# A change to a kernel

A Trainium2 kernel in raw Bass. Each change is traced through the code before it is run; then its result is given, and at the end why.

## The inputs

From the reference program:

~~~python
D_MODEL = 1024
BATCH = 1
SEQ = 256
DEPTH = 2
GRID_W = 64
CTX_LEN = 256
HEAD_DIM = 64
N_SLOTS = D_MODEL // HEAD_DIM
CONV_CH = D_MODEL // 2
CONV_W = 3
NA_HEADS = N_SLOTS // 2
NA_ROWS = 8
NA_COLS = 16
SWA_HEADS = N_SLOTS // 2
SWA_KV_HEADS = max(1, SWA_HEADS // 4)
SWA_WINDOW = 128
BLOCK = 128
DIFF_HEADS = N_SLOTS // 4
D_FF = 256 * math.ceil(8 * D_MODEL / 3 / 256)
N_EXPERTS = 8
TOP_K = 2
D_FF_EXPERT = D_FF // 2
ROPE_THETA = 10000.0
EPS = 1e-6
NEG = -1e30
N_EVEN = (DEPTH + 1) // 2
N_ODD = DEPTH // 2
NA_W = NA_HEADS * HEAD_DIM
EV_Q = 3 * CONV_CH + NA_W
EV_KV = 2 * NA_W
EV_OUT = CONV_CH + NA_W
C_Q = SWA_HEADS * HEAD_DIM
C_KV = SWA_KV_HEADS * HEAD_DIM
D_QK = DIFF_HEADS * 2 * HEAD_DIM
D_V = DIFF_HEADS * 2 * HEAD_DIM
OD_Q = C_Q + D_QK
OD_KV = 2 * C_KV + D_QK + D_V
OD_OUT = C_Q + D_V
NORM_EPS = 1e-6
D_FF_2 = 2816
CONV_CH_2 = 1024
CONV_WIDTH = 31
SSM_D_INNER = 1024
SSM_HEAD_DIM = 64
SSM_HEADS = SSM_D_INNER // SSM_HEAD_DIM
SSM_GROUPS = 2
def setup_inputs(seed=0):
    out = dict(first_inputs(seed))
    for name, value in second_inputs(seed + 1).items():
        if name != "x":
            out[name + "_2"] = value
    return out
def setup_inputs(seed=0):
    import zlib
    import numpy as np
    out = dict(_drawn_inputs(seed))
    spreads = {}
    factors = {'ev_q_g': 8.0,
     'ev_k_g': 8.0,
     'ev_rpb': 8.0,
     'od_cq_g': 8.0,
     'od_ck_g': 8.0,
     'od_sink': 8.0,
     'od_dq_g': 6.592,
     'od_dk_g': 3.808,
     'od_lam_q1': 2.892,
     'od_lam_k2': 4.086,
     'od_subln_g': 3.364,
     'conv_dw_b_2': 2.708,
     'conv_ln_b_2': 5.211,
     'ssm_conv_b_2': 3.173}
    for name, (base, spread) in spreads.items():
        noise = np.random.default_rng([zlib.crc32(name.encode()), seed]).standard_normal(out[name].shape)
        drawn = base * np.exp(spread * noise) if base else spread * noise
        out[name] = jnp.asarray(drawn.astype(out[name].dtype))
    for name, factor in factors.items():
        out[name] = (out[name] * factor).astype(out[name].dtype)
    return out
~~~

## The kernel

This version passes the check below. Parts that the changes do not touch are left out, as marked.

~~~python
from contextlib import ExitStack
import concourse.bass as bass
from concourse import mybir
import numpy as np
F32 = mybir.dt.float32
F32R = mybir.dt.float32r
ACT = mybir.ActivationFunctionType
ALU = mybir.AluOpType
AX = mybir.AxisListType
P = 128
TOK = 256
NT = TOK // P
D = 1024
KD = D // P
N = 512
HD = 64
RAWS = 4
EPS = 1e-6
LAM_INIT = 0.8 - 0.6 * float(np.exp(-0.3))
FF = 2816
FE = 1408
EXPERTS = 8
HYB = 4624
TAPS = 31
SSM_H = 16
STOP = 99
# ... lines 27 to 29 left out
        self.turn = None
        self.per = 0
    def at(self, ahead=0):
        if self.turn is None:
            return self.n + ahead
        return self.turn * self.per + (self.n + ahead)
# ... lines 36 to 39 left out
class Turns:
    def __init__(self, turn, times, counts):
        self.times = times
        self.start = [(c, c.n, per) for c, per in counts]
        for c, per in counts:
            c.turn, c.per = turn, per
    def end(self):
        for c, n, per in self.start:
            assert c.n == n + per, (c.n, n, per)
            c.turn, c.n = None, n + per * self.times
class Chain:
    def __init__(self, eng, sem, plan, key):
        self.eng, self.sem, self.plan, self.key, self.n = eng, sem, plan, key, 0
    def put(self, ins, name=None):
        ins.then_inc(self.sem, 1)
        self.n += 1
        for each in name if isinstance(name, tuple) else (name,):
            if each:
                self.plan["new"][each] = (self.key, self.n)
        return ins
    def link(self, ins, name=None):
        self.put(ins, name)
        self.eng.wait_ge(self.sem, self.n)
def constants():
    i = np.arange(P)
    ident = np.eye(P)
    upto = (i[:, None] <= i[None, :]) * 1.0
    after = (i[:, None] > i[None, :]) * 1.0
    pick = np.zeros((P, 2))
    pick[[0, 2, 4], 0] = 1
    pick[[1, 3, 4], 1] = 1
    lat = np.repeat(pick[:, 0:1], P, 1)
# ... lines 72 to 78 stand in the diff
    c0 = np.clip(col - 8, 0, 64 - 16)
    near = np.where((kcol >= c0[..., None]) & (kcol < c0[..., None] + 16), 0.0, -1e30)
# ... lines 81 to 96 left out
def program(nc, a, out, plan):
    plan["new"] = {}
    old = plan["old"]
    ctx = ExitStack()
    sems = {}
    def sem(name):
        if name not in sems:
            sems[name] = ctx.enter_context(nc.semaphore(name))
        return sems[name]
    def sb(name, shape, dt=F32):
        return ctx.enter_context(nc.sbuf_tensor(name, shape, dt))
# ... lines 108 to 110 left out
    raw = [sb(f"raw{i}", [P, 4, N]) for i in range(RAWS)]
    whi = [sb(f"whi{i}", [P, 2, N], F32R) for i in range(4)]
    wlo = [sb(f"wlo{i}", [P, 2, N], F32R) for i in range(4)]
    xhi = sb("xhi", [P, KD, TOK], F32R)
    xlo = sb("xlo", [P, KD, TOK], F32R)
# ... lines 116 to 126 stand in the diff
    ss = sb("ss", [P, 96])
    negm = sb("negm", [P, 64])
    den = sb("den", [P, 64])
    mhalf = sb("mhalf", [P, 96])
    seed = sb("seed", [P, 2])
    logits = sb("logits", [P, NT, EXPERTS])
    rank = sb("rank", [P, NT, EXPERTS])
    gate = sb("gate", [P, NT, EXPERTS])
    dtraw = sb("dtraw", [P, NT, SSM_H])
    ones = sb("ones", [P, P])
# ... lines 137 to 139 left out
    cmp = sb("cmp", [P, EXPERTS * EXPERTS])
    cmp2 = sb("cmp2", [P, EXPERTS * EXPERTS])
# ... lines 142 to 144 left out
    def region(prefix, **parts):
        inner = ExitStack()
        got = {}
        for name, (shape, dt) in parts.items():
            got[name] = inner.enter_context(nc.sbuf_tensor(f"{prefix}_{name}", shape, dt))
        inner.close()
        layouts.append(got)
        return got
# ... lines 153 to 165 left out
    R_G = region("g", p=([P, NT, HYB], F32), pad=([P, 12, TOK + 3], F32), xc=([P, 12, TOK], F32),
# ... lines 167 to 172 stand in the diff
                 one=([P, P], F32R))
    psum = [ctx.enter_context(nc.psum_tensor(f"bank{i}", [P, N], F32)) for i in range(8)]
    G, U, O, T = psum[0:2], psum[2:4], psum[4:6], psum[6:8]
# ... lines 176 to 198 left out
    class Load:
        def __init__(self, eng):
            self.eng, self.r = eng, Count()
        def unit(self, src, kt, n):
            slot = self.r.n % RAWS
            if self.r.n >= RAWS:
                self.eng.wait_ge(sem("w_lo"), twice(self.r, 2 - 2 * RAWS))
            to = raw[slot][:, 0:3:2, 0:n] if kt == 2 else raw[slot][:, 0:kt, 0:n]
            self.eng.dma_start(to, src).then_inc(sem(f"raw_in{slot}"), 16)
            self.r.n += 1
# ... lines 209 to 211 left out
    class Split:
        def __init__(self, eng, high):
            self.eng, self.high = eng, high
            self.r = Count()
# ... lines 216 to 227 stand in the diff
                    if self.r.turn is not None:
                        v = self.r.turn * (16 * self.r.per // RAWS) + v
# ... lines 230 to 254 stand in the diff
                self.r.n += 1
    class Use:
# ... lines 257 to 259 left out
        def unit(self, xh, xl, k0, kt, n, banks, start, stop):
# ... lines 261 to 263 left out
                self.eng.wait_ge(sem("w_lo"), twice(self.r, j + 1))
# ... lines 265 to 282 left out
    FFN_SEMS = ("silu_done", "product_ready", "turned", "turned_hi", "turned_lo", "y_done")
# ... lines 284 to 293 stand in the diff
    def load_ffn(ld, w1, w3, w2, f):
        ws = widths(f)
        def pair(c0, n):
            for w in (w1, w3):
                ld.columns(w, D, c0, n)
# ... lines 299 to 319 left out
        def counts(self, per, pairs, ys):
            c = [(self.s.r, per), (self.pairs, pairs), (self.ys, ys)]
            if isinstance(self.s, Split):
                c.append((self.s.used, per))
            return c
    class FfnPe(Ffn):
        def turn_over(self, n):
            self.eng.wait_ge(sem("product_ready"), self.pairs.at(0))
            self.eng.wait_ge(sem("turned_lo"), self.pairs.at(-1))
            for f in range(n // P):
                for t in range(NT):
                    c = (f % 2) * TOK + t * P
                    ins = nc.tensor.transpose(T[f // 2][:, c:c + P], hs[:, t, f * P:f * P + P], ident)
            ins.then_inc(sem("turned"), 1)
        def pair(self, n, former):
            self.eng.wait_ge(sem("silu_done"), self.pairs.at(0))
            self.s.unit(xhi, xlo, 0, 4, n, G, True, False)
            if former:
                self.turn_over(former)
            self.s.unit(xhi, xlo, 4, 4, n, G, False, True)
            self.eng.wait_ge(sem("product_ready"), self.pairs.at(0))
            self.eng.wait_ge(sem("y_done"), self.ys.at(0))
            self.s.unit(xhi, xlo, 0, 4, n, U, True, False)
            self.s.unit(xhi, xlo, 4, 4, n, U, False, True)
            self.pairs.n += 1
# ... lines 345 to 348 left out
                self.eng.wait_ge(sem("y_done"), self.ys.at(0))
                if c == 1:
                    self.eng.wait_ge(sem("product_ready"), self.pairs.at(0))
                for n, (k0, kt) in enumerate(spans(f // P)):
                    if c == 0:
                        self.eng.wait_ge(sem("turned_lo"), self.pairs.at(0 if k0 + kt > last_tile else -1))
# ... lines 355 to 358 left out
    class FfnAct(Ffn):
        def turned_hi(self, n, tile):
            def work():
                self.eng.wait_ge(sem("turned"), self.pairs.at(0))
                if not isinstance(tile, int):
                    self.eng.wait_ge(sem("turned"), 1)
                for b in range(0, n, TOK):
                    k = min(2, (n - b) // P)
                    at = slice(tile + b // P, tile + b // P + k) if isinstance(tile, int) \
                        else bass.ds(tile + b // P, k)
                    ins = nc.scalar.activation(hhi[:, at, :].rearrange("p k t -> p (k t)"),
                                               T[b // TOK][:, 0:k * TOK], ACT.Copy)
                ins.then_inc(sem("turned_hi"), 1)
            return work
        def pair(self, n, former, tile):
            def silu():
                self.eng.wait_ge(sem("product_ready"), self.pairs.at(0))
                for t in range(NT):
                    ins = nc.scalar.activation(sg[:, t, 0:n], G[t][:, 0:n], ACT.Silu)
                ins.then_inc(sem("silu_done"), 1)
            self.s.step(self.turned_hi(former, tile) if former else None)
            self.s.step(silu)
            self.s.step()
            self.s.step()
            self.pairs.n += 1
        def down(self, f, post=None):
            ws = widths(f)
            last = len(spans(f // P)) - 1
            for c, banks in enumerate((O, U)):
                for n, _ in enumerate(spans(f // P)):
                    self.s.step(self.turned_hi(ws[-1], (len(ws) - 1) * 4) if c == n == 0
                                else (lambda: post(c, banks)) if post and n == last else None)
            self.ys.n += 2
    class FfnDve(Ffn):
        def turned_lo(self, n, tile):
            def work():
                self.eng.wait_ge(sem("turned_hi"), self.pairs.at(0))
                for b in range(0, n, TOK):
                    k = min(2, (n - b) // P)
                    at = slice(tile + b // P, tile + b // P + k) if isinstance(tile, int) \
                        else bass.ds(tile + b // P, k)
                    flat = "p k t -> p (k t)"
                    ins = nc.vector.tensor_tensor(hlo[:, at, :].rearrange(flat), T[b // TOK][:, 0:k * TOK],
# ... lines 402 to 424 stand in the diff
                def half_of_y():
                    if post:
# ... lines 427 to 437 stand in the diff
                                else half_of_y if n == last else None)
            self.ys.n += 2
    def dense(side, post=None):
# ... lines 441 to 443 left out
        with side.eng.Fori(1, full) as i:
            turns = Turns(i - 1, full - 1, side.counts(PER_PAIR, 1, 0))
            side.pair(*((N, N) if pe else (N, N, (i - 1) * 4)))
            turns.end()
# ... lines 448 to 467 stand in the diff
            self.chain = Chain(eng, sem(f"{key}_done"), plan, key)
            self.put, self.link = self.chain.put, self.chain.link
            self.outs = Count()
        def after(self, *names):
            for name in names:
                if plan["dry"]:
                    continue
                key, n = old[name]
                self.eng.wait_ge(sem(f"{key}_done"), n)
    def project_load(ld, w, k, cols_, first=0, extra=None):
# ... lines 478 to 481 left out
    def project_pe(e, s, xs, cols_, tag, extra=None):
        for c in range(0, cols_, N):
            n = min(N, cols_ - c)
            if e.outs.n >= 3:
                e.eng.wait_ge(sem("out_done"), e.outs.n - 2)
# ... lines 487 to 495 left out
    def project_act(e, s, k, cols_, to, extra=None, post=None):
# ... lines 497 to 538 left out
    xf = y[:, :, :].rearrange("p t d -> p (t d)").rearrange("p (k c) -> p k c", k=KD)
# ... lines 540 to 542 left out
        pairs = [G, U, O]
# ... lines 544 to 546 left out
        banks = norm_banks(e, tag[:3] == "in_")
# ... lines 548 to 557 left out
    def norm_dve(e, src, tag, to=None):
# ... lines 559 to 572 left out
        banks = norm_banks(e, tag[:3] == "in_")
# ... lines 574 to 582 left out
                    e.put(ins, f"{tag}:xT{b}")
# ... lines 584 to 596 stand in the diff
        else:
            e.link(nc.vector.tensor_copy(seed[:, 1:2], seed[:, 0:1]))
# ... lines 599 to 605 stand in the diff
    srow, ssig, mr = (R_S[n] for n in ("srow", "ssig", "mr"))
# ... lines 607 to 610 left out
    def setup_pool(e):
# ... lines 612 to 614 left out
        for tile, row, src in prm_src:
            side_load(e, params[row:row + src.shape[0], tile, :], src, "params")
# ... lines 617 to 622 stand in the diff
        e.put(nc.tensor.transpose(psum[4][:, 0:16], srow[0:16, :], ident[0:16, 0:16]), "scol")
# ... lines 624 to 667 left out
        for g, part in enumerate((2, 5)):
# ... lines 669 to 672 left out
        bank = (G, U, O)[e.outs.n % 3][0]
        for k0 in (0, 4):
# ... lines 675 to 683 left out
        e.eng.wait_ge(sem("y_done"), ffn.ys.n)
        for _ in EARLY:
# ... lines 686 to 698 left out
        bank = (G, U, O)[e.outs.n % 3][0]
        part, c0 = c // 2, c * N % D
        to = {0: mr[0:4, c0:c0 + N], 1: mr[0:4, D + c0:D + c0 + N], 2: gates[0:4, 0, c0:c0 + N],
              3: late_rows[0:4, c0:c0 + N], 4: late_rows[0:4, D + c0:D + c0 + N],
              5: gates[0:4, 1, c0:c0 + N]}[part]
# ... lines 704 to 725 left out
        for _ in EARLY:
# ... lines 727 to 739 left out
    SC, PT = psum[0:2], psum[2:4]
# ... lines 741 to 743 left out
        last = len(items)
# ... lines 745 to 812 left out
    def over(col_ap, heads, width):
        return col_ap.rearrange("p (h o) -> p h o", o=1).broadcast_to([P, heads, width])
# ... lines 815 to 874 left out
        both = p_e[:, st, t, 1536:2560].rearrange("p (a h d) -> p a h d", a=2, d=HD)
# ... lines 876 to 974 left out
    def heads_out_act(e, tag, first=4, scale=1.0):
# ... lines 976 to 1044 left out
        part, c = src[:, t, hd * HD:(hd + n) * HD], root_at(src, t, hd)
        e.link(nc.vector.tensor_tensor(by_head(part), by_head(part), over(ss[:, c:c + n], n, HD), ALU.mult))
    def odd_gain_dve(e, src, hd, n, t, name=None):
        part, g0 = src[:, t, hd * HD:(hd + n) * HD], gain_at(src, hd)
# ... lines 1049 to 1051 left out
        part = src[:, t, hd * HD:(hd + n) * HD]
# ... lines 1053 to 1055 left out
        part = src[:, t, hd * HD:(hd + n) * HD]
# ... lines 1057 to 1123 left out
    def window_sinks_dve(e, base):
        e.eng.wait_ge(sem("exp_done"), base + 16)
        e.eng.wait_ge(sem("max_done"), base + 16)
# ... lines 1127 to 1134 left out
    def diff_out_dve(e, base):
        e.eng.wait_ge(sem("out_ready"), base + 16)
        e.eng.wait_ge(sem("exp_done"), base + 16)
# ... lines 1138 to 1153 left out
        e.after("subln:root")
# ... lines 1155 to 1182 stand in the diff
        e.link(nc.vector.tensor_tensor(vtop[:, 6:8], vtop[:, 4:6], vtop[:, 2:4], ALU.mult))
        for t in range(NT):
            e.link(nc.vector.tensor_scalar(gate[:, t, :], rank[:, t, :], 0.0, vtop[:, 4 + t:5 + t], ALU.is_equal,
                                           ALU.mult))
# ... lines 1187 to 1195 stand in the diff
                e.after(f"{tag}:y{c}")
            at = 84 + 2 * t + c
# ... lines 1198 to 1234 left out
    def conf_pool(e, dep):
# ... lines 1236 to 1242 stand in the diff
        if k % 2:
# ... lines 1244 to 1295 left out
        for half in range(2):
# ... lines 1297 to 1328 left out
        for pair in (DVE_TILES,):
# ... lines 1330 to 1345 left out
        for half in range(2):
# ... lines 1347 to 1387 left out
        e.link(nc.scalar.activation(ABS, ABS, ACT.Exp, scale=-1.0))
        e.link(nc.scalar.activation(ABS, ABS, ACT.Ln, bias=onec[:, 0:1]))
# ... lines 1390 to 1488 left out
        step = lambda ap: ap.rearrange("p (o h) -> p o h", o=1).broadcast_to([P, NT, SSM_H])
# ... lines 1490 to 1493 left out
        e.link(nc.vector.scalar_tensor_tensor(out=DT.rearrange("p t h -> p (t h)"), in0=DT.rearrange("p t h -> p (t h)"),
                                              scalar=0.0, in1=ABS.rearrange("p t h -> p (t h)"),
                                              op0=ALU.max, op1=ALU.add))
# ... lines 1497 to 1660 left out
    with ctx:
        block = ctx.enter_context(nc.Block())
        @block.sync
        def _(sp):
# ... lines 1665 to 1673 left out
            if on(3):
                mod_load(ld, 1, EARLY)
                for st, (n, first) in enumerate(((OW, 0), (OW - OQ, OQ))):
# ... lines 1677 to 1688 stand in the diff
                project_load(ld, a["hyb_w_out_2"][0], 2 * D, D)
# ... lines 1690 to 1699 left out
            if not plan["dry"]:
                key, n = old["final"]
                sp.wait_ge(sem("dve_done"), n)
            sp.dma_start(out[0].rearrange("(t p) d -> p t d", p=P), h[:, :, :]).then_inc(sem("stored"), 16)
            sp.wait_ge(sem("stored"), 16)
# ... lines 1705 to 1744 left out
        def _(act):
# ... lines 1746 to 1776 left out
            if on(3):
# ... lines 1778 to 1790 left out
                heads_out_act(e, "att_w", 0)
# ... lines 1792 to 1802 stand in the diff
                norm_act(e, h, "in_h", lambda k: gain_b2(0, 2)[:, k:k + 1], None, "ra0:h")
# ... lines 1804 to 1824 left out
        def _(dve):
# ... lines 1826 to 1858 left out
            if on(3):
# ... lines 1860 to 1868 left out
                e.eng.wait_ge(sem("out_done"), e.outs.n)
# ... lines 1870 to 1875 left out
                        cut_x(e, "cat_o", ((i - 4) // 2,), lambda b: f"att_w:oT{b}")
# ... lines 1877 to 1889 stand in the diff
                e.eng.wait_ge(sem("y_done"), f.ys.n)
# ... lines 1891 to 1894 left out
                e.eng.wait_ge(sem("out_done"), e.outs.n)
# ... lines 1896 to 1900 left out
            if on(6):
                for i, tag in enumerate(("a1", "b0")):
                    norm_dve(e, h, tag)
                    dense(f, lambda c, banks: post_gain_dve(e, "r" + tag, 2 + i, c, banks))
                    e.eng.wait_ge(sem("y_done"), f.ys.n)
# ... lines 1906 to 1919 left out
                e.eng.wait_ge(sem("y_done"), f.ys.n)
# ... lines 1921 to 1923 left out
        def _(pe):
# ... lines 1925 to 1927 left out
            pe.sem_inc(sem("turned"), 1)
# ... lines 1929 to 1954 left out
            if on(3):
# ... lines 1956 to 1966 left out
                project_pe(e, s, [(xhi, xlo, KD)], D, "out_o")
# ... lines 1968 to 1977 stand in the diff
                dense(f)
# ... lines 1979 to 1982 left out
                e.eng.wait_ge(sem("out_done"), e.outs.n)
# ... lines 1984 to 2010 left out
    rows, width = TOK // 64, 64
# ... lines 2012 to 2024 left out
    plan = {"old": {}, "dry": True, "stop": STOP}
    build(plan)
    plan = {"old": plan["new"], "dry": False, "stop": STOP}
# ... lines 2028 to 2030 left out
~~~

## The check

Each version is built for the chip and then run in the instruction-level simulator with its race detector on. The run must end, and the outputs must be finite and agree with the reference within bounds. A version can fail by a data race, a semaphore race, a deadlock, NaN or inf, wrong values, a read of memory that it has not written, or a refusal by the build. The simulator fills memory that was never written with NaN and refuses most reads of bytes that still belong to an earlier tile.

## Change 1, to the kernel above

~~~diff
--- before.py
+++ after.py
@@ -72,7 +72,8 @@
     ctx = np.repeat(pick[:, 1:2], P, 1)
     e = np.arange(EXPERTS)
     before = np.broadcast_to((e[None, :] < e[:, None]).reshape(1, -1) * 1.0, (P, EXPERTS * EXPERTS))
-    base = np.concatenate([ident, upto, after, lat, ctx, before, pick], 1)
+    iota = np.broadcast_to(np.arange(TOK + 1) * 1.0, (P, TOK + 1))
+    base = np.concatenate([ident, upto, after, lat, ctx, before, pick, iota], 1)
     tok = np.arange(TOK).reshape(NT, P).T
     key = np.arange(TOK)
     col, kcol = tok % 64, key % 64
@@ -116,11 +117,12 @@
     tmp = sb("tmp", [P, NT, D])
     gates = sb("gates", [P, 2, D])
     spad = sb("spad", [P, KD, P], F32R)
-    kb = sb("kb", [P, 5 * P + 64 + 2])
+    kb = sb("kb", [P, 5 * P + 64 + 2 + TOK + 1])
     ident, upto, after = kb[:, 0:P], kb[:, P:2 * P], kb[:, 2 * P:3 * P]
     pick_lat, pick_ctx = kb[:, 3 * P:4 * P], kb[:, 4 * P:5 * P]
     before = kb[:, 5 * P:5 * P + 64]
     pick = kb[:, 5 * P + 64:5 * P + 66]
+    from0, from1 = kb[:, 5 * P + 66:5 * P + 66 + TOK], kb[:, 5 * P + 67:5 * P + 67 + TOK]
     cols = sb("cols", [P, 5, P])
     mod = sb("mod", [P, 4, KD, 2])
     scal = sb("scal", [P, 2, KD, 2])
@@ -167,6 +169,13 @@
                  a1=([P, 2, 4, P], F32), dt=([P, 6, NT, SSM_H], F32), row=([P, 3, SSM_H], F32),
                  dec=([P, 2, SSM_H], F32))
     R_G2 = region("g2", p=([P, NT, HYB], F32), x2hi=([P, KD, TOK], F32R), x2lo=([P, KD, TOK], F32R))
+    FT = FE // P
+    R_M = region("m", hhi=([P, FT, TOK], F32R), hlo=([P, FT, TOK], F32R), xmhi=([P, NT, D], F32R),
+                 xmlo=([P, NT, D], F32R), ohi=([P, NT, D], F32R), olo=([P, NT, D], F32R),
+                 sel=([P, NT, TOK], F32R), selT=([P, 2, NT, TOK], F32R), mask=([P, NT, EXPERTS], F32),
+                 kept=([P, NT, EXPERTS], F32), turn=([P, EXPERTS], F32), order=([P, EXPERTS * EXPERTS], F32),
+                 slot=([P, NT, EXPERTS], F32), weight=([P, NT, EXPERTS], F32), share=([P, NT], F32),
+                 ids=([P, EXPERTS], mybir.dt.int32))
     QKV = 4608
     R_A = region("a", p=([P, NT, QKV], F32), qT=([P, 12, TOK], F32), kT=([P, 12, TOK], F32),
                  dist=([P, NT, TOK], F32R), dil=([P, 3, NT, TOK], F32R), slope=([P, 8, P], F32R),
@@ -216,12 +225,17 @@
             self.used = Count()
             self.total = old.get("units", (0, 10 ** 6))[1]
             self.beside, self.steps = None, 0
+            self.shapes, self.until = {}, None
         def with_(self, beside):
             self.beside, self.steps = beside, 0
         def half(self, j):
             if self.r.turn is None and self.r.n >= self.total:
                 return
             slot, s = self.r.n % RAWS, (2 * self.r.n + j) % 4
+            rows, n = 2, N
+            if self.r.turn is None and self.r.n in self.shapes:
+                rows, n = self.shapes[self.r.n][j], self.shapes[self.r.n][2]
+            part, whole = raw[slot][:, 2 * j:2 * j + rows, 0:n], whi[s][:, 0:rows, 0:n]
             if self.high:
                 if j == 0:
                     v = 16 * (self.r.n // RAWS + 1)
@@ -230,25 +244,27 @@
                     self.eng.wait_ge(sem(f"raw_in{slot}"), v)
                 if 2 * self.r.n + j >= 4:
                     self.eng.wait_ge(sem("w_used"), twice(self.r, j - 3))
-                nc.scalar.activation(whi[s][:, :, :], raw[slot][:, 2 * j:2 * j + 2, :], ACT.Copy)\
-                    .then_inc(sem("w_hi"), 1)
+                nc.scalar.activation(whole, part, ACT.Copy).then_inc(sem("w_hi"), 1)
             else:
                 self.eng.wait_ge(sem("w_hi"), twice(self.r, j + 1))
-                nc.vector.tensor_tensor(wlo[s][:, :, :], raw[slot][:, 2 * j:2 * j + 2, :],
-                                        whi[s][:, :, :].bitcast(F32), ALU.subtract)\
+                nc.vector.tensor_tensor(wlo[s][:, 0:rows, 0:n], part, whole.bitcast(F32), ALU.subtract)\
                     .then_inc(sem("w_lo"), 1)
         def step(self, between=None):
-            self.half(0)
+            ahead = self.until is None or self.r.n < self.until
+            if ahead:
+                self.half(0)
             self.used.n += 1
             if between:
                 self.eng.wait_ge(sem("w_used"), twice(self.used, 0))
                 between()
-            self.half(1)
-            self.r.n += 1
+            if ahead:
+                self.half(1)
+                self.r.n += 1
             if self.beside:
                 self.beside(self.steps)
                 self.steps += 1
         def first(self):
+            self.until = None
             for _ in range(2):
                 self.half(0)
                 self.half(1)
@@ -284,10 +300,9 @@
     def widths(f):
         return [N] * (f // N) + ([f % N] if f % N else [])
     def spans(k):
-        step = 3 if k == FE // P else 4
-        return [(k0, min(step, k - k0)) for k0 in range(0, k, step)]
-    PER_PAIR, PER_EXPERT = 4, 4 * len(widths(FE)) + 2 * len(spans(FE // P))
-    assert PER_EXPERT % RAWS == 0 and PER_PAIR % RAWS == 0
+        return [(k0, min(4, k - k0)) for k0 in range(0, k, 4)]
+    PER_PAIR = 4
+    assert PER_PAIR % RAWS == 0
     hs = tmp[:, :, N:2 * N]
     sg = tmp[:, :, 0:N]
     hhi, hlo = R_F["hhi"], R_F["hlo"]
@@ -402,23 +417,18 @@
                                                   hhi[:, at, :].bitcast(F32).rearrange(flat), ALU.subtract)
                 ins.then_inc(sem("turned_lo"), 1)
             return work
-        def pair(self, n, former, tile, gate_of=None):
+        def pair(self, n, former, tile):
             def product():
                 self.eng.wait_ge(sem("silu_done"), self.pairs.at(1))
                 for t in range(NT):
-                    if gate_of is None:
-                        ins = nc.vector.tensor_tensor(hs[:, t, 0:n], sg[:, t, 0:n], U[t][:, 0:n], ALU.mult)
-                    else:
-                        ins = nc.vector.scalar_tensor_tensor(
-                            out=hs[:, t, 0:n], in0=sg[:, t, 0:n], scalar=gate[:, t, bass.ds(gate_of, 1)],
-                            in1=U[t][:, 0:n], op0=ALU.mult, op1=ALU.mult)
+                    ins = nc.vector.tensor_tensor(hs[:, t, 0:n], sg[:, t, 0:n], U[t][:, 0:n], ALU.mult)
                 ins.then_inc(sem("product_ready"), 1)
             self.s.step(self.turned_lo(former, tile) if former else None)
             self.s.step()
             self.s.step()
             self.s.step(product)
             self.pairs.n += 1
-        def down(self, f, add, post=None):
+        def down(self, f, post=None):
             ws = widths(f)
             last = len(spans(f // P)) - 1
             for c, banks in enumerate((O, U)):
@@ -427,11 +437,7 @@
                         post(c, banks).then_inc(sem("y_done"), 1)
                         return
                     for t in range(NT):
-                        part = y[:, t, c * N:c * N + N]
-                        if add:
-                            ins = nc.vector.tensor_tensor(part, part, banks[t][:, :], ALU.add)
-                        else:
-                            ins = nc.vector.tensor_copy(part, banks[t][:, :])
+                        ins = nc.vector.tensor_copy(y[:, t, c * N:c * N + N], banks[t][:, :])
                     ins.then_inc(sem("y_done"), 1)
                 for n, _ in enumerate(spans(f // P)):
                     self.s.step(self.turned_lo(ws[-1], (len(ws) - 1) * 4) if c == n == 0
@@ -448,20 +454,8 @@
         side.pair(*((FF % N, N) if pe else (FF % N, N, (full - 1) * 4)))
         if pe:
             side.down(FF)
-        elif isinstance(side, FfnDve):
-            side.down(FF, False, post)
         else:
             side.down(FF, post)
-    def experts(side):
-        pe, dve = isinstance(side, FfnPe), isinstance(side, FfnDve)
-        with side.eng.Fori(0, EXPERTS) as e:
-            turns = Turns(e, EXPERTS, side.counts(PER_EXPERT, len(widths(FE)), 2))
-            former = None
-            for j, n in enumerate(widths(FE)):
-                side.pair(*((n, former) if pe else (n, former, 4 * (j - 1)) + ((e,) if dve else ())))
-                former = n
-            side.down(*((FE, True) if dve else (FE,)))
-            turns.end()
     class Engine:
         def __init__(self, eng, key):
             self.eng, self.key = eng, key
@@ -584,13 +578,14 @@
     def follow(e, s, tag, pairs=4):
         for b in range(pairs):
             s.needs[2 * b] = lambda b=b: e.after(f"{tag}:x{b}")
-    def resid_pe(e, tag, pick_, g, *deps):
+    GATES = (psum[6], psum[7])
+    def resid_pe(e, tag, pick_, g, *deps, banks=GATES):
         e.after(*deps)
         for c in range(2):
-            ins = nc.tensor.matmul(psum[6 + c][:, :], pick_[0:5, :], gates[0:5, g, c * N:c * N + N],
+            ins = nc.tensor.matmul(banks[c][:, :], pick_[0:5, :], gates[0:5, g, c * N:c * N + N],
                                    start=True, stop=True)
         e.put(ins, tag + ":gate")
-    def resid_dve(e, hh, tag, outs=None):
+    def resid_dve(e, hh, tag, outs=None, banks=GATES):
         e.after(tag + ":gate")
         if outs is not None:
             e.eng.wait_ge(sem("out_done"), outs)
@@ -599,7 +594,7 @@
         for t in range(NT):
             for c in range(2):
                 part = y[:, t, c * N:c * N + N]
-                e.put(nc.vector.tensor_tensor(part, part, psum[6 + c][:, :], ALU.mult))
+                e.put(nc.vector.tensor_tensor(part, part, banks[c][:, :], ALU.mult))
             e.eng.wait_ge(e.chain.sem, e.chain.n)
             e.link(nc.vector.tensor_tensor(hh[:, t, :], hh[:, t, :], y[:, t, :], ALU.add),
                    (f"{tag}:h{t}", tag + ":h"))
@@ -617,6 +612,7 @@
         for n, t in (("x", h), ("ctx", hc)):
             side_load(e, t[:, :, :], a[n][0].rearrange("(t p) d -> p t d", p=P), n)
         e.link(nc.gpsimd.memset(mhalf[:, :], -0.5), "mhalf")
+        e.link(nc.gpsimd.memset(ones[:, :], 1.0), "ones")
     def setup_pe(e):
         loaded(e, "base")
         loaded(e, "c", 2)
@@ -1155,28 +1151,77 @@
         for t in range(NT):
             e.link(nc.vector.tensor_tensor(heads(tmp[:, t, 0:N]), heads(tmp[:, t, 0:N]),
                                            over(ss[:, t * 4:t * 4 + 4], 4, P), ALU.mult), "att_d:o")
+    mhi, mlo, xmhi, xmlo, ohi, olo, sel, selT, mask, kept, turn, order, slot_of, weight, share, ids = R_M.values()
+    flatM = lambda ap: ap.rearrange("p k t -> p (k t)")
+    pairs8 = lambda ap: ap.rearrange("p (e j) -> p e j", j=EXPERTS)
+    def wide(i):
+        return 2 if i < 3 else 1
+    EXPERT_SPANS = spans(FT)
+    UNITS = [(2, 2, n) for n in widths(FE) for _ in range(PER_PAIR)] + \
+        [(min(2, kt), max(0, kt - 2), N) for _ in range(2) for _, kt in EXPERT_SPANS]
+    EXPERT_SHAPES = UNITS * EXPERTS
+    def expert_shapes(s, ahead):
+        for i, shape in enumerate(EXPERT_SHAPES):
+            s.shapes[s.used.n + ahead + i] = shape
+        s.until = s.used.n + ahead
+    def moe_norm_dve(e):
+        for t in range(NT):
+            e.after(f"moe:root{t}")
+            e.put(nc.vector.tensor_scalar(tmp[:, t, :], h[:, t, :], ss[:, t:t + 1], None, ALU.mult), f"moe:xn{t}")
     def router_pe(e):
+        e.after("moe:xf7")
         for t in range(NT):
             for k in range(KD):
                 ins = nc.tensor.matmul(psum[4 + t][:, 0:EXPERTS], xf[:, k, t * P:t * P + P],
                                        router[:, k * EXPERTS:(k + 1) * EXPERTS], start=k == 0, stop=k == KD - 1)
         e.put(ins, "logits")
+        for t in range(NT):
+            for k in range(KD):
+                ins = nc.tensor.transpose((G, T)[t][k // 4][:, k % 4 * P:k % 4 * P + P], xf[:, k, t * P:t * P + P],
+                                          ident)
+        e.put(ins, "rows_ps")
+        e.after("masks_moe", "ones")
+        at = lambda i: psum[4][:, 64 + 8 * i:72 + 8 * i]
+        nc.tensor.matmul(at(0), upto, mask[:, 0, :], start=True, stop=True)
+        nc.tensor.matmul(at(1), upto, mask[:, 1, :], start=True, stop=False)
+        nc.tensor.matmul(at(1), ones[:, :], mask[:, 0, :], start=False, stop=True)
+        nc.tensor.matmul(at(2), ones[:, :], mask[:, 0, :], start=True, stop=False)
+        e.put(nc.tensor.matmul(at(2), ones[:, :], mask[:, 1, :], start=False, stop=True), "counts")
+    def ranks_dve(e, of, to):
+        lj = of.rearrange("p (o j) -> p o j", o=1).broadcast_to([P, EXPERTS, EXPERTS])
+        le = over(of, EXPERTS, EXPERTS)
+        e.link(nc.vector.tensor_tensor(pairs8(cmp[:, :]), lj, le, ALU.is_gt))
+        e.link(nc.vector.tensor_tensor(pairs8(cmp2[:, :]), lj, le, ALU.is_equal))
+        e.link(nc.vector.tensor_tensor(cmp2[:, :], cmp2[:, :], before, ALU.mult))
+        e.link(nc.vector.tensor_tensor(cmp[:, :], cmp[:, :], cmp2[:, :], ALU.add))
+        e.link(nc.vector.tensor_reduce(to, pairs8(cmp[:, :]), AX.X, ALU.add))
+    def picked_dve(e, of, to):
+        e.link(nc.vector.tensor_tensor(pairs8(cmp[:, :]), pairs8(order[:, :]),
+                                       of.rearrange("p (o j) -> p o j", o=1).broadcast_to([P, EXPERTS, EXPERTS]),
+                                       ALU.mult))
+        e.link(nc.vector.tensor_reduce(to, pairs8(cmp[:, :]), AX.X, ALU.add))
     def router_dve(e):
         e.after("logits")
         for t in range(NT):
             e.link(nc.vector.tensor_copy(logits[:, t, :], psum[4 + t][:, 0:EXPERTS]))
-        e.link(nc.vector.memset(y[:, :, :], 0.0))
-        pairs = lambda ap: ap.rearrange("p (e j) -> p e j", j=EXPERTS)
+        for t in range(NT):
+            ranks_dve(e, logits[:, t, :], rank[:, t, :])
+            e.link(nc.vector.tensor_scalar(mask[:, t, :], rank[:, t, :], 1.5, None, ALU.is_lt), "masks_moe")
         for t in range(NT):
             e.link(nc.vector.max(top[:, t, :], logits[:, t, :]))
             e.link(nc.vector.tensor_tensor(vtop[:, t:t + 1], top[:, t, 1:2], top[:, t, 0:1], ALU.subtract), "gap")
-            lj = logits[:, t:t + 1, :].broadcast_to([P, EXPERTS, EXPERTS])
-            le = over(logits[:, t, :], EXPERTS, EXPERTS)
-            e.link(nc.vector.tensor_tensor(pairs(cmp[:, :]), lj, le, ALU.is_gt))
-            e.link(nc.vector.tensor_tensor(pairs(cmp2[:, :]), lj, le, ALU.is_equal))
-            e.link(nc.vector.tensor_tensor(cmp2[:, :], cmp2[:, :], before, ALU.mult))
-            e.link(nc.vector.tensor_tensor(cmp[:, :], cmp[:, :], cmp2[:, :], ALU.add))
-            e.link(nc.vector.tensor_reduce(rank[:, t, :], pairs(cmp[:, :]), AX.X, ALU.add))
+        e.after("counts")
+        e.link(nc.vector.tensor_copy(kept[:, 0, :], psum[4][:, 80:88]))
+        ranks_dve(e, kept[:, 0, :], turn[:, :])
+        e.link(nc.vector.tensor_tensor(pairs8(order[:, :]), over(from0[:, 0:EXPERTS], EXPERTS, EXPERTS),
+                                       turn[:, :].rearrange("p (o j) -> p o j", o=1)
+                                       .broadcast_to([P, EXPERTS, EXPERTS]), ALU.is_equal))
+        picked_dve(e, from0[:, 0:EXPERTS], kept[:, 1, :])
+        e.link(nc.vector.tensor_copy(ids[:, :], kept[:, 1, :]), "expert ids")
+        for t in range(NT):
+            e.link(nc.vector.tensor_tensor(mask[:, t, :], mask[:, t, :], psum[4][:, 64 + 8 * t:72 + 8 * t], ALU.mult))
+            picked_dve(e, mask[:, t, :], slot_of[:, t, :])
+        select_dve(e, 0)
         e.after("gap exp")
         e.link(nc.vector.tensor_scalar(vtop[:, 4:6], vtop[:, 2:4], 1.0, None, ALU.add))
         e.link(nc.vector.reciprocal(vtop[:, 4:6], vtop[:, 4:6]))
@@ -1187,9 +1232,251 @@
             e.link(nc.vector.tensor_scalar(cmp[:, 0:EXPERTS], rank[:, t, :], 1.0, vtop[:, 6 + t:7 + t],
                                            ALU.is_equal, ALU.mult))
             e.link(nc.vector.tensor_tensor(gate[:, t, :], gate[:, t, :], cmp[:, 0:EXPERTS], ALU.add))
+            picked_dve(e, gate[:, t, :], weight[:, t, :])
+        e.put(nc.vector.tensor_copy(seed[:, 1:2], seed[:, 0:1]), "weights0")
+        for t in range(NT):
+            e.after(f"rows_hi{t}")
+            for b in range(2):
+                rows = slice(b * N, b * N + N)
+                e.put(nc.vector.tensor_tensor(xmlo[:, t, rows], (G, T)[t][b][:, :], xmhi[:, t, rows].bitcast(F32),
+                                              ALU.subtract), "rows_lo")
     def router_act(e):
+        e.after("rows_ps")
+        for t in range(NT):
+            for b in range(2):
+                e.put(nc.scalar.activation(xmhi[:, t, b * N:b * N + N], (G, T)[t][b][:, :], ACT.Copy), f"rows_hi{t}")
         e.after("gap")
         e.link(nc.scalar.activation(vtop[:, 2:4], vtop[:, 0:2], ACT.Exp), "gap exp")
+    def select_dve(e, i):
+        n = wide(i) * P
+        for t in range(NT):
+            e.put(nc.vector.tensor_scalar(sel[:, t, 0:n], from1[:, 0:n], slot_of[:, t, i:i + 1], None, ALU.is_equal),
+                  f"sel{i}")
+    def select_pe(e, i):
+        e.after(f"sel{i}", "weights0")
+        for j in range(wide(i)):
+            for t in range(NT):
+                mine = sel[:, t, j * P:j * P + P].bitcast(F32)
+                nc.tensor.transpose(G[j][:, t * P:t * P + P], mine, ident)
+            for t in range(NT):
+                ins = nc.tensor.matmul(G[j][:, TOK:TOK + 1], sel[:, t, j * P:j * P + P].bitcast(F32),
+                                       weight[:, t, i:i + 1], start=t == 0, stop=t == NT - 1)
+        e.put(ins, f"sel_ps{i}")
+    def gather_pe(e, i, r):
+        n = wide(i) * P
+        for banks, rows in ((G, xmhi), (T, xmlo)):
+            for k in range(4):
+                at = k * n
+                for t in range(NT):
+                    ins = nc.tensor.matmul(banks[at // N][:, at % N:at % N + n],
+                                           rows[:, t, (4 * r + k) * P:(4 * r + k) * P + P], sel[:, t, 0:n],
+                                           start=t == 0, stop=t == NT - 1)
+        e.put(ins, f"moe_ps{i}{r}")
+    def gather_act(e, i, r):
+        w = wide(i)
+        e.after(f"moe_ps{i}{r}")
+        for banks, x_ in ((G, xhi), (T, xlo)):
+            for j in range(w):
+                k0, ks = 4 * r + 2 * j, 4 // w
+                e.put(nc.scalar.activation(x_[:, k0:k0 + ks, 0:w * P],
+                                           banks[j][:, :].rearrange("p (k t) -> p k t", k=ks), ACT.Copy), f"moe_x{i}{r}")
+    def select_act(e, i):
+        e.after(f"sel_ps{i}")
+        for j in range(wide(i)):
+            e.put(nc.scalar.activation(share[:, j:j + 1], G[j][:, TOK:TOK + 1], ACT.Copy))
+            e.put(nc.scalar.activation(selT[:, i % 2, j, :], G[j][:, 0:TOK], ACT.Copy), f"selT{i}")
+    def sum_banks(i):
+        return [O, T] if wide(i) == 2 else [(G[1], O[1]), (U[1], T[1])]
+    def scatter_pe(e, i):
+        w = wide(i)
+        e.after(f"selT{i}")
+        for c in range(2):
+            for t in range(NT):
+                bank = sum_banks(i)[c][t]
+                for j in range(w):
+                    for part in (ohi, olo):
+                        first = j == 0 and part is ohi and (w == 2 or i == 3)
+                        last = j == w - 1 and part is olo and (w == 2 or i == EXPERTS - 1)
+                        ins = nc.tensor.matmul(bank[:, :], selT[:, i % 2, j, t * P:t * P + P],
+                                               part[:, j, c * N:c * N + N], start=first, stop=last)
+        e.put(ins, f"scattered{i}")
+    def added_dve(e, i):
+        e.after(f"scattered{i}")
+        for c in range(2):
+            for t in range(NT):
+                part = y[:, t, c * N:c * N + N]
+                bank = sum_banks(i)[c][t]
+                if i == 0:
+                    e.put(nc.vector.tensor_copy(part, bank[:, :]), f"added{i}")
+                else:
+                    e.put(nc.vector.tensor_tensor(part, part, bank[:, :], ALU.add), f"added{i}")
+    def experts_pe(e, f):
+        s = f.s
+        def turn_over(i, n):
+            w = wide(i)
+            e.eng.wait_ge(sem("product_ready"), f.pairs.at(0))
+            e.eng.wait_ge(sem("turned_lo"), f.pairs.at(-1))
+            for q in range(n // P):
+                for t in range(w):
+                    c = q * w * P + t * P
+                    ins = nc.tensor.transpose(T[c // N][:, c % N:c % N + P], hs[:, t, q * P:q * P + P], ident)
+            ins.then_inc(sem("turned"), 1)
+        e.after("rows_lo")
+        select_pe(e, 0)
+        e.after("selT0")
+        gather_pe(e, 0, 0)
+        e.after("moe_x00")
+        gather_pe(e, 0, 1)
+        for i in range(EXPERTS):
+            w = wide(i)
+            former = None
+            for j, n in enumerate(widths(FE)):
+                e.eng.wait_ge(sem("silu_done"), f.pairs.at(0))
+                if j == 0:
+                    e.after(f"moe_x{i}0")
+                s.unit(xhi, xlo, 0, 4, n, G[:w], True, False)
+                if j == 0:
+                    e.after(f"moe_x{i}1")
+                    if i:
+                        e.eng.wait_ge(sem("y_done"), f.ys.at(0))
+                        scatter_pe(e, i - 1)
+                else:
+                    if j == 1 and 1 <= i <= 3:
+                        e.after(f"added{i - 1}")
+                    turn_over(i, former)
+                s.unit(xhi, xlo, 4, 4, n, G[:w], False, True)
+                e.eng.wait_ge(sem("product_ready"), f.pairs.at(0))
+                e.eng.wait_ge(sem("y_done"), f.ys.at(0))
+                s.unit(xhi, xlo, 0, 4, n, U[:w], True, False)
+                s.unit(xhi, xlo, 4, 4, n, U[:w], False, True)
+                f.pairs.n += 1
+                former = n
+            last_tile = (len(widths(FE)) - 1) * 4
+            for c, banks in enumerate((O, U)):
+                e.eng.wait_ge(sem("y_done"), f.ys.at(0))
+                if c == 1:
+                    e.eng.wait_ge(sem("product_ready"), f.pairs.at(0))
+                for u, (k0, kt) in enumerate(EXPERT_SPANS):
+                    if c == 0:
+                        e.eng.wait_ge(sem("turned_lo"), f.pairs.at(0 if k0 + kt > last_tile else -1))
+                    s.unit(mhi, mlo, k0, kt, N, banks[:w], u == 0, k0 + kt == FT)
+                    if c == 0 and u == 0:
+                        turn_over(i, former)
+                        if i + 1 < EXPERTS:
+                            e.eng.wait_ge(sem("silu_done"), f.pairs.at(0))
+                            select_pe(e, i + 1)
+                    if i + 1 < EXPERTS and c == 0 and u == 2:
+                        e.after(f"selT{i + 1}")
+                        gather_pe(e, i + 1, 0)
+                    if i + 1 < EXPERTS and c == 1 and u == 1:
+                        e.after(f"moe_x{i + 1}0")
+                        gather_pe(e, i + 1, 1)
+            f.ys.n += 2
+        e.eng.wait_ge(sem("y_done"), f.ys.at(0))
+        scatter_pe(e, EXPERTS - 1)
+    def turned_views(i, n, tile):
+        w = wide(i)
+        for b in range(0, n * w, N):
+            k = min(N, n * w - b) // (w * P)
+            at = tile + b // (w * P)
+            yield mhi[:, at:at + k, 0:w * P], mlo[:, at:at + k, 0:w * P], \
+                T[b // N][:, 0:k * w * P].rearrange("p (k t) -> p k t", k=k)
+    def experts_act(e, f):
+        s = f.s
+        def turned_hi(i, n, tile):
+            def work():
+                e.eng.wait_ge(sem("turned"), f.pairs.at(0))
+                for hi_, _, bank in turned_views(i, n, tile):
+                    ins = nc.scalar.activation(hi_, bank, ACT.Copy)
+                ins.then_inc(sem("turned_hi"), 1)
+            return work
+        select_act(e, 0)
+        gather_act(e, 0, 0)
+        gather_act(e, 0, 1)
+        s.first()
+        for i in range(EXPERTS):
+            w = wide(i)
+            former = None
+            for j, n in enumerate(widths(FE)):
+                def silu():
+                    e.eng.wait_ge(sem("product_ready"), f.pairs.at(0))
+                    for t in range(w):
+                        ins = nc.scalar.activation(sg[:, t, 0:n], G[t][:, 0:n], ACT.Silu)
+                    ins.then_inc(sem("silu_done"), 1)
+                s.step(turned_hi(i, former, (j - 1) * 4) if former else None)
+                s.step(silu)
+                s.step()
+                s.step()
+                f.pairs.n += 1
+                former = n
+            def out_hi(c, banks):
+                for t in range(w):
+                    e.put(nc.scalar.activation(ohi[:, t, c * N:c * N + N], banks[t][:, :], ACT.Copy), f"ohi{i}{c}")
+            def turned_and_selected():
+                turned_hi(i, former, (len(widths(FE)) - 1) * 4)()
+                if i + 1 < EXPERTS:
+                    select_act(e, i + 1)
+            s.step(turned_and_selected)
+            s.step()
+            s.step(lambda: out_hi(0, O))
+            if i + 1 < EXPERTS:
+                gather_act(e, i + 1, 0)
+            s.step()
+            s.step()
+            if i + 1 < EXPERTS:
+                gather_act(e, i + 1, 1)
+            s.step(lambda: out_hi(1, U))
+            f.ys.n += 2
+    def experts_dve(e, f):
+        s = f.s
+        def turned_lo(i, n, tile):
+            def work():
+                e.eng.wait_ge(sem("turned_hi"), f.pairs.at(0))
+                for hi_, lo_, bank in turned_views(i, n, tile):
+                    ins = nc.vector.tensor_tensor(lo_, bank, hi_.bitcast(F32), ALU.subtract)
+                ins.then_inc(sem("turned_lo"), 1)
+            return work
+        s.first()
+        for i in range(EXPERTS):
+            w = wide(i)
+            former = None
+            for j, n in enumerate(widths(FE)):
+                def product():
+                    e.eng.wait_ge(sem("silu_done"), f.pairs.at(1))
+                    if j == 0:
+                        e.after(f"selT{i}")
+                    for t in range(w):
+                        ins = nc.vector.scalar_tensor_tensor(out=hs[:, t, 0:n], in0=sg[:, t, 0:n],
+                                                             scalar=share[:, t:t + 1], in1=U[t][:, 0:n],
+                                                             op0=ALU.mult, op1=ALU.mult)
+                    ins.then_inc(sem("product_ready"), 1)
+                    if j == 0 and i + 1 < EXPERTS:
+                        select_dve(e, i + 1)
+                s.step(turned_lo(i, former, (j - 1) * 4) if former else None)
+                s.step((lambda: added_dve(e, i - 1)) if j == 0 and 1 <= i <= 3 else None)
+                s.step()
+                s.step(product)
+                f.pairs.n += 1
+                former = n
+            def out_lo(c, banks):
+                e.after(f"ohi{i}{c}")
+                for t in range(w):
+                    ins = nc.vector.tensor_tensor(olo[:, t, c * N:c * N + N], banks[t][:, :],
+                                                  ohi[:, t, c * N:c * N + N].bitcast(F32), ALU.subtract)
+                ins.then_inc(sem("y_done"), 1)
+            s.step(turned_lo(i, former, (len(widths(FE)) - 1) * 4))
+            s.step()
+            s.step(lambda: out_lo(0, O))
+            s.step()
+            s.step()
+            s.step(lambda: out_lo(1, U))
+            f.ys.n += 2
+        e.after(f"scattered{EXPERTS - 1}")
+        for c in range(2):
+            for t in range(NT):
+                part = y[:, t, c * N:c * N + N]
+                e.put(nc.vector.tensor_tensor(part, part, sum_banks(EXPERTS - 1)[c][t][:, :], ALU.add))
+        e.eng.wait_ge(e.chain.sem, e.chain.n)
     def post_sums_act(e, tag, c, banks):
         for t in range(NT):
             if t == 1:
@@ -1236,7 +1523,6 @@
         e.after(dep)
         side_load(e, xhead[:, :, :], a["hyb_w_in_2"][0, :, HYB - SSM_H:HYB].rearrange("(k p) e -> p k e", p=P), "xhead")
         e.link(nc.gpsimd.memset(hpad[:, :, 0:TAPS - 1], 0.0), "hpad zero")
-        e.link(nc.gpsimd.memset(ones[:, :], 1.0), "ones")
     DVE_TILES, PE_TILES = range(0, KD // 2), range(KD // 2, KD)
     diagonals = [t_[:, :, :].rearrange("p t d -> p (t d)").rearrange("p (j c) -> p j c", c=P) for t_ in (y, tmp)]
     def diagonal_tap(k, j):
@@ -1677,12 +1963,14 @@
                     project_load(ld, a["od_w_in"][0], D, n, first, late(1, st, lambda c: mod_load(ld, 1, (c,))))
                 project_load(ld, a["od_w_out"][0], D, D)
             if on(4):
-                with sp.Fori(0, EXPERTS) as x:
-                    turns = Turns(x, EXPERTS, [(ld.r, PER_EXPERT)])
+                if not plan["dry"]:
+                    key, n = old["expert ids"]
+                    sp.wait_ge(sem("dve_done"), n)
+                for i in range(EXPERTS):
+                    x = sp.value_load(ids[0:1, i:i + 1], min_val=0, max_val=EXPERTS - 1)
                     load_ffn(ld, a["moe_w1"][0, bass.ds(x, 1)].rearrange("o k n -> (o k) n"),
                              a["moe_w3"][0, bass.ds(x, 1)].rearrange("o k n -> (o k) n"),
                              a["moe_w2"][0, bass.ds(x, 1)].rearrange("o k n -> (o k) n"), FE)
-                    turns.end()
             if on(5):
                 load_ffn(ld, *ffn2_weights(0, 0), FF)
                 project_load(ld, a["hyb_w_in_2"][0], D, HYB - SSM_H)
@@ -1792,11 +2080,12 @@
                 attn_act(e, ATT0[3], D_ITEMS)
                 e.after("sublng")
                 heads_out_act(e, "att_d", 4, sublng[:, 0:1])
+                expert_shapes(s, 4)
                 project_act(e, s, D, D, lambda t, c, n: y[:, t, c:c + n])
             if on(4):
                 norm_act(e, h, "moe", lambda k: scal[:, 1, k, 0:1], lambda k: mod[:, 2, k, 0:1], "res_o:h")
                 router_act(e)
-                experts(f)
+                experts_act(e, f)
             if on(5):
                 norm_act(e, h, "a0", lambda k: gain_b2(0, 0)[:, k:k + 1], None, "res_m:h")
                 dense(f, lambda c, banks: post_sums_act(e, "ra0", c, banks))
@@ -1877,13 +2166,14 @@
                 attn_dve(e, ATT0[3], D_ITEMS, None, every=window_half)
                 diff_out_dve(e, ATT0[3])
                 cut_x(e, "cat_o", range(2, 4), lambda b: f"att_d:oT{b}")
+                expert_shapes(s, 4)
                 project_dve(e, s, D, D)
                 resid_dve(e, h, "res_o", e.outs.n)
             if on(4):
-                norm_dve(e, h, "moe")
+                moe_norm_dve(e)
                 router_dve(e)
-                experts(f)
-                resid_dve(e, h, "res_m")
+                experts_dve(e, f)
+                resid_dve(e, h, "res_m", banks=(psum[0], psum[6]))
             if on(5):
                 norm_dve(e, h, "a0")
                 dense(f, lambda c, banks: post_gain_dve(e, "ra0", 0, c, banks))
@@ -1968,10 +2258,9 @@
                 resid_pe(e, "res_o", pick_lat, 0)
             if on(4):
                 norm_pe(e, "moe")
-                e.after("moe:x")
                 router_pe(e)
-                experts(f)
-                resid_pe(e, "res_m", pick_lat, 1)
+                experts_pe(e, f)
+                resid_pe(e, "res_m", pick_lat, 1, banks=(psum[0], psum[6]))
             if on(5):
                 norm_pe(e, "a0", "res_m:h")
                 follow(e, s, "a0")
~~~

### Trace

1. Hunks in order.
   - `base` gains `iota` (257 columns); `kb` grows to match, with `from0` and `from1` cut from it.
   - Region `R_M` is added.
   - `Split` gains `shapes` and `until`; `spans` now always steps by 4.
   - `FfnDve` loses `gate_of` and `add`; the looped `experts` is removed.
   - `resid_pe`/`resid_dve` take `banks`.
   - `ones` is set in `setup_pool`.
   - The router adds masks, counts, ordering, ids and row transposes (psum 0, 1, 4, 6, 7).
   - New select, gather, scatter, `added_dve`, `experts_pe`, `experts_act` and `experts_dve` use G, U, O, T, `xhi`, `xlo` and `y`.
   - SP reads `ids` by `value_load`. The engine blocks call the new functions, and `res_m` uses psum 0 and 6.

2. Constants. `kb` is 640+64+2+257 = 963 columns, the same as `base`. `from0` starts at 706 with values 0..255; `from1` starts at 707 with values 1..256. `before` and `pick` keep their offsets.

3. Space. `R_M` holds 22528 for `hhi` and `hlo`, 32768 for `xmhi` to `olo`, 2048+4096 for `sel` and `selT`, and about 600 more: about 62 KB. The printed parts of `R_A` alone (36864+12288+12288+2048+6144+4096) exceed that, so the overlay does not grow. `kb` grows by 1028 bytes.

4. Capacity. Is one tile enough from `wide(3)` on? 256 tokens pick 2 experts each, 512 in all. The fourth largest count cannot exceed 128, and the largest cannot exceed 256. Closed.

5. Order and slots. `ranks_dve` counts greater entries plus equal earlier ones, giving 0 to the largest. `order[i, j]` is 1 where `turn[j] == i`, so `picked_dve` permutes correctly. `at(1)` adds the whole of tile 0 to tile 1's inclusive count; unmasked tokens get slot 0, which `from1` never matches. Each start in psum 4 clears bits but not data, as the Trainium skill's PSUM page says, and its groups are consecutive. `at(2)` is columns 80:88, the columns copied to `kept`.

6. First writers. `ones` is linked in `setup_pool` before `e.after("masks_moe", "ones")`. `weight` is filled and linked before `weights0`, and `sel0` names the last write of `sel`. `xmhi` comes under `rows_hi`, `xmlo` under `rows_lo`, and PE waits for `rows_lo` before G is overwritten by `select_pe(0)`. `y` still holds `xf` until `added_dve(0)`, which follows `scattered0`, after the PE transposes. The bodies producing `moe:root` and `moe:xf7` are left out.

7. Weight stream. Could splitting ahead deadlock against the DMA that waits for ids? Before `project_*`, `until = used + 4`, and D by D takes 4 units. With `r = used + 2`, two steps split ahead and two do not; `first()` in experts then splits two. SP's wait for `expert ids` needs no expert weight, so no cycle exists.

8. Shapes. Widths are 512, 512, 384 with 4 units each; spans of 11 are 4, 4, 3, twice. That is 18 units per expert, 144 in all. kt=3 gives halves of 2 and 1 rows, matching `raw[..., 0:3, ...]`.

9. Persistent banks. From i=3 the sums stay in G[1], O[1], U[1], T[1]. Narrow experts write only G[0], U[0], O[0], T[0] (turn-over columns 0..511, gather columns 0..511). `first` is true at i=3 only. Scatters 0 to 2 use O and T, and PE waits `added{i-1}` before the j=1 turn-over. `res_m` uses psum 0 and 6, disjoint from the final adds.

10. Gather round 0 of the next expert. It follows unit 14 (c=0, u=2). Before that unit PE waited for `turned_lo` at(0), since 11 > 8, so T is free. G held select data, and `e.after(f"selT{i + 1}")` covers its readers. Closed.

11. Gather round 1. After unit 16 (c=1, u=1), PE waits `moe_x{i+1}0`, then writes all of G and T again and posts `moe_ps{i+1}1`. ACT's `gather_act(e, i + 1, 1)` then reads `G[j]` and `T[j]`. Which wait stands between those reads and PE's next G write? PE runs unit 17 into U, then for the next expert: `wait_ge(sem("silu_done"), f.pairs.at(0))`, `e.after(f"moe_x{i}0")`, and `s.unit(xhi, xlo, 0, 4, n, G[:w], True, False)`. The wait on `moe_x{i}1` comes only after that unit.

12. Is it closed indirectly through `w_lo`? Unit 18 (the next expert's unit 0) is split two steps ahead. At ACT step 16, `r.n` is 18 and both halves are issued inside that step. The ACT code is `s.step(); s.step(); gather_act(e, i + 1, 1); s.step(lambda: out_hi(1, U))`. The two halves therefore precede `gather_act` on ACT, and their `w_hi` increments do not cover its reads. DVE's low half needs only `w_hi`; its step 16 has no between work. Thus `w_lo` for unit 18 can be complete before ACT reads G.

13. Other waits. `silu_done` at(0) counts the last silu of expert i, long past. `moe_x{i}0` is an earlier count of ACT's chain. Unit 17's weights are split at step 15. `y_done` at(0), which would imply `ohi{i}1` and so the gather copies, stands after unit 0. Nothing orders the accesses.

14. For expert 0 the order is different: `gather_act(e, 0, 1)` precedes `s.first()`, so `w_lo` for its unit 0 covers the reads. At i=1, PE writes G[0] and G[1] while ACT may still be copying them to `xhi` tiles 4..7. For i≥3 the same holds on G[0]. Unit 17 is 3 weight tiles over two output banks (one from expert 3 on) and may outlast the copies in time, but duration is not an order. The Trainium skill's PSUM page asks for a semaphore guard by bank × quadrant between TensorE and a ScalarE reader.

15. Remaining places. T is next written by scatter, after `moe_x{i}1`. `share` and `selT` are rewritten after `product_ready`; `sel` is rewritten after unit 3, later than the PE gathers. `xhi` tiles 0..3 are rewritten after unit 14, when no unit reads them. These close.

16. The forecast is a data race on G: ACT's second gather copy of expert 1 against PE's first unit of expert 1, unordered in the code for every i≥1. What keeps it from certainty is that unit 17 may hide it from a detector that sees only actual overlap. Values and counts otherwise trace right.

Verdict before the run: it fails with a data race (chance of passing: 22 in 100).

### Result

The version failed with a data race.

~~~text
PsumBankConflict: PSUM bank conflict (core 0): Activation READ(bank0) and the earlier PE WRITE(bank0) both use PSUM bank 0, partitions 0-31, and nothing orders them: the earlier instruction is PE instruction #4839 and engine Activation is only synchronized with PE instructions through #4820.
Prior Instruction I-15689 :  PE Matmult wait:S[w_lo]>=381 out=[dt.float32@bank0_set:[[512, 128], [1, 512]]] in=[dt.float32r@whi0_set:[[1024, 128], [1, 512]], dt.float32r@xhi_set:[[2048, 128], [1, 128]]] start_tensor_calc=True stop_tensor_calc=False tile_size=(128, 128) tile_position=(0, 0) 
Current Instruction I-3498 : ACT Activation wait:S[pe_done]>=59 out=[dt.float32r@xhi_set+1024:[[2048, 128], [1, 512]]] in=[dt.float32@bank0_set:[[512, 128], [1, 512]], 0, 1, 0] func=ActivationFunctionType.Copy  update:S[act_done]++1
~~~

## Trying a fix

Step 11 found it. The Activation read of bank 0 into `xhi` at offset 1024, tiles 4 to 7, is `gather_act(e, 1, 1)`. The PE write waiting for `w_lo` 381 is expert 1's first unit into `G[0]`. The `moe_x{i}1` wait must precede that unit.

~~~diff
--- before.py
+++ after.py
@@ -1334,8 +1334,7 @@
                 e.eng.wait_ge(sem("silu_done"), f.pairs.at(0))
                 if j == 0:
-                    e.after(f"moe_x{i}0")
+                    e.after(f"moe_x{i}1")
                 s.unit(xhi, xlo, 0, 4, n, G[:w], True, False)
                 if j == 0:
-                    e.after(f"moe_x{i}1")
                     if i:
                         e.eng.wait_ge(sem("y_done"), f.ys.at(0))
~~~

Both gather rounds are on ACT's chain, so the wait for `moe_x{i}1` also covers `moe_x{i}0` and every read of G and T. No cycle appears: `gather_act(e, i + 1, 1)` needs only `moe_ps{i+1}1`, which PE posts before this wait, and `first()` comes after the copies for expert 0. No count or space changes. The risk is a hidden fault in later experts, chiefly in the sum banks or the closing `res_m`. Chance of passing: 80 in 100.

The patched version passed the check.

The pass confirms that the late `moe_x{i}1` wait was the fault, and the check found no second one; the patched version was not run on a chip. The patch cures it, giving up the overlap of the first unit with the round 1 copies. The wait also takes in the T copies, which G does not need. The forecast's "every read of G and T" is too wide: `turned_lo` reads T on DVE, under its own waits. The forecast's "tiles 4 to 7" is too wide: the read of bank 0 in the message covers 512 columns from offset 1024, which are tiles 4 and 5, while tiles 6 and 7 come from `G[1]`. The printed code shows no other place to mend.

## Why change 1 failed

The rule comes from the message and from the Trainium skill's PSUM page: a TensorE write and a ScalarE read of one bank and quadrant need a semaphore between them. Before the change no gather passed through G; PE waited for `moe:x` before the expert loop, and `silu_done` guarded G inside it. On a chip, overlap raises `PSUM_COLLISION`, and an early write destroys gathered data; not run.

The trace in hindsight. Steps 11 to 13 decided it.

Two side statements are too wide.
- Step 11, "writes all of G and T again": from expert 3 on, 4 x 128 columns fill only G[0] and T[0], as step 14 says for G.
- Step 15, "T is next written by scatter": expert 0 has no scatter before its `turn_over`, and from expert 4 on scatter writes T[1], while T[0] is next written by `turn_over`. All of these come after `moe_x{i}1`, so the closing holds.

Step 16's doubt is settled: the checker objects to missing order ("nothing orders them"), so unit 17's duration hides nothing. Step 6 left the bodies behind `moe:root` and `moe:xf7` open; the patched version settles them for the simulator only.

To carry over. When a gather for the next loop trip borrows the PSUM banks of that trip's first matmul, check that a wait that covers the copies out stands before that matmul. A wait for split weights covers them only if the split it counts is ordered after the copies.
